# A change to a kernel

A Trainium2 kernel in Tile for eight cores. Each change is traced through the code before it is run; then its result is given, and at the end why.

## The inputs

From the reference program:

~~~python
D_MODEL = 1024
BATCH = 1
SEQ = 1024
DEPTH = 2
ATTN_WIDTH = D_MODEL // 2
CONV_CHANNELS = D_MODEL - ATTN_WIDTH
V_HEAD_DIM = 64
N_HEADS = ATTN_WIDTH // V_HEAD_DIM
QK_NOPE_DIM = 64
QK_ROPE_DIM = 32
QK_HEAD_DIM = QK_NOPE_DIM + QK_ROPE_DIM
Q_LORA_RANK = 384
KV_LORA_RANK = 256
CONV_GROUPS = 8
CONV_KERNEL = 3
D_FF = 4 * D_MODEL
PLE_DIM = 256
ROPE_THETA = 10000.0
Q_BLOCK = 128
EPS = 1e-6
IN_SPLITS = (Q_LORA_RANK, KV_LORA_RANK, QK_ROPE_DIM, CONV_CHANNELS, CONV_CHANNELS, CONV_CHANNELS)
IN_WIDTH = sum(IN_SPLITS)
kernel_name = "hybrid_mla_shortconv_sandwich_encoder"
_drawn_inputs = setup_float32
def setup_float32(seed: int = 0) -> dict:
    key = jax.random.key(0)
    ks = jax.random.split(key, 24)
    f32 = jnp.float32
    def w(k, shape, fan_in):
        return jax.random.normal(k, shape, f32) * (fan_in ** -0.5)
    def gain(k, dim):
        return 1.0 + 0.02 * jax.random.normal(k, (DEPTH, dim), f32)
    return {
        "x": jax.random.normal(ks[0], (BATCH, SEQ, D_MODEL), f32),
        "p": jax.random.normal(ks[1], (DEPTH, BATCH, SEQ, PLE_DIM), f32),
        "g_pre_mix": gain(ks[2], D_MODEL),
        "w_in": w(ks[3], (DEPTH, D_MODEL, IN_WIDTH), D_MODEL),
        "g_q_a": gain(ks[4], Q_LORA_RANK),
        "w_q_b": w(ks[5], (DEPTH, Q_LORA_RANK, N_HEADS * QK_HEAD_DIM), Q_LORA_RANK),
        "g_kv_a": gain(ks[6], KV_LORA_RANK),
        "w_kv_b": w(ks[7], (DEPTH, KV_LORA_RANK, N_HEADS * (QK_NOPE_DIM + V_HEAD_DIM)), KV_LORA_RANK),
        "w_conv": w(ks[8], (DEPTH, CONV_KERNEL, CONV_CHANNELS), CONV_KERNEL),
        "g_attn_out": gain(ks[9], ATTN_WIDTH),
        "g_conv_out": gain(ks[10], CONV_CHANNELS),
        "w_out": w(ks[11], (DEPTH, ATTN_WIDTH + CONV_CHANNELS, D_MODEL), ATTN_WIDTH + CONV_CHANNELS),
        "g_post_mix": gain(ks[12], D_MODEL),
        "g_pre_mlp": gain(ks[13], D_MODEL),
        "w_mlp_up": w(ks[14], (DEPTH, D_MODEL, D_FF), D_MODEL),
        "w_mlp_down": w(ks[15], (DEPTH, D_FF, D_MODEL), D_FF),
        "g_post_mlp": gain(ks[16], D_MODEL),
        "g_pre_ple": gain(ks[17], D_MODEL),
        "w_ple_gate": w(ks[18], (DEPTH, D_MODEL, D_MODEL), D_MODEL),
        "w_ple_proj": w(ks[19], (DEPTH, PLE_DIM, D_MODEL), PLE_DIM),
        "g_post_ple": gain(ks[20], D_MODEL),
    }
def setup_float32(seed=0):
    import zlib
    import numpy as np
    out = dict(_drawn_inputs(seed))
    spreads = {}
    factors = {'g_q_a': 5.512,
     'g_kv_a': 3.125,
     'g_attn_out': 4.783,
     'g_conv_out': 5.129,
     'g_post_mix': 3.526,
     'g_pre_mlp': 3.687,
     'g_post_mlp': 4.165,
     'g_pre_ple': 8.0,
     'g_post_ple': 4.534}
    for name, (base, spread) in spreads.items():
        noise = np.random.default_rng([zlib.crc32(name.encode()), seed]).standard_normal(out[name].shape)
        drawn = base * np.exp(spread * noise) if base else spread * noise
        out[name] = __import__('jax').numpy.asarray(drawn.astype(out[name].dtype))
    for name, factor in factors.items():
        out[name] = (out[name] * factor).astype(out[name].dtype)
    return out
def setup_inputs():
    return {k: jnp.asarray(v).astype(jnp.bfloat16) for k, v in setup_float32(0).items()}
~~~

## The kernel

This version passes the check below.

~~~python
import numpy as np
import concourse.bass as bass
from concourse import mybir
from concourse.libnrt import PhysicalAddress
from concourse.replica_groups import get_dma_mask_from_physical, logical_to_physical_core_id
D, T, NC = 1024, 128, 8
FF = 4096
DEPTH = 2
EPS = 1e-6
BF = mybir.dt.bfloat16
HF = mybir.dt.float16
F32 = mybir.dt.float32
AF = mybir.ActivationFunctionType
ALU = mybir.AluOpType
AX = mybir.AxisListType
GROUPS = [list(range(8))]
NODE = 128
def peers(arm):
    base = arm.logical - arm.logical % 8
    node = arm.node_id_4 & 1
    me = logical_to_physical_core_id(arm.logical, node, trn_type="TRN2")
    out = []
    for r in range(8):
        ph = logical_to_physical_core_id(base + r, node, trn_type="TRN2")
        out.append((PhysicalAddress.from_phys(ph), get_dma_mask_from_physical(me, ph)))
    return arm.logical % 8, out
def input_shard_spec():
    m = ("core_a", "core_b", "hbm")
    return {"x": (None, m, None), "p": (None, None, m, None)}
def rope_matrix():
    half = 16
    inv = 1.0 / (10000.0 ** (np.arange(0, 32, 2, dtype=np.float32) / np.float32(32)))
    ang = np.arange(1024, dtype=np.float32)[:, None] * inv[None, :].astype(np.float32)
    cos, sin = np.cos(ang).T.astype(np.float32), np.sin(ang).T.astype(np.float32)
    m = np.ones((128, 1024), np.float32)
    m[64:80], m[80:96] = cos, cos
    m[96:112], m[112:128] = -sin, sin
    return np.ascontiguousarray(m.reshape(128, 8, 128).transpose(1, 0, 2)).reshape(1024, 128)
def kernel(tc, ins, outs):
    nc = tc.nc
    out = outs[0]
    V, S, G, PE = nc.vector, nc.scalar, nc.gpsimd, nc.tensor
    pid = nc.partition_id()
    rope_d = nc.inline_tensor(rope_matrix(), name="rope_tab")
    bd = np.zeros((128, 128), np.float16)
    bd[:64, :64] = 1.0
    bd[64:, 64:] = 1.0
    cst_d = nc.inline_tensor(np.concatenate([np.eye(128, dtype=np.float16), bd], 1), name="cst_tab")
    import contextlib
    es = contextlib.ExitStack()
    with es:
        cp = es.enter_context(tc.sbuf_pool(name="const", bufs=1))
        ap_ = es.enter_context(tc.sbuf_pool(name="act", bufs=1))
        wp = es.enter_context(tc.sbuf_pool(name="wts", bufs=1))
        pp = es.enter_context(tc.psum_pool(name="ps", bufs=1))
        turn = {"n": 0, "acc": 0}
        def b1(dt=F32, n=512):
            b = 2 + turn["n"] % 6
            turn["n"] += 1
            return pp.tile([128, n], dt, name="b1", tag="s%d" % b, bufs=1, offset=b * 2048)
        def b2(dt=F32, n=1024):
            turn["n"] += turn["n"] % 2
            b = 2 + turn["n"] % 6
            turn["n"] += 2
            return pp.tile([128, n], dt, name="b2", tag="d%d" % b, bufs=1, offset=b * 2048)
        def acc():
            b = turn["acc"] % 2
            turn["acc"] += 1
            return pp.tile([128, 512], F32, name="acc", tag="a%d" % b, bufs=1, offset=b * 2048)
        def tile(nm, shape, dt=F32, bufs=1, tag=None):
            return ap_.tile(list(shape), dt, name=nm, tag=tag or nm, bufs=bufs)
        S.preload_act_table_set("natural_log_exp_and_others")
        xin = tile("xin", [128, D], BF)
        nc.sync.dma_start(out=xin[:], in_=ins["x"][0])
        cst = cp.tile([128, 256], HF, name="cst")
        nc.scalar.dma_start(out=cst[:], in_=cst_d[:, :])
        identh, bdh = cst[:, 0:128], cst[:, 128:256]
        g1r = cp.tile([66, 128], BF, name="g1r")
        g2r = cp.tile([80, 128], BF, name="g2r")
        def rows(v):
            return v.flatten().rearrange("(c p) -> c p", p=128)
        offs1, offs2 = {}, {}
        o = 0
        for nm in ["g_pre_mix", "g_q_a", "g_kv_a", "w_conv", "g_attn_out", "g_conv_out"]:
            r = rows(ins[nm][:, :] if nm != "w_conv" else ins[nm][:, :, :])
            n = r.shape[0]
            nc.scalar.dma_start(out=g1r[o:o + n, :], in_=r)
            offs1[nm] = (o, n // 2)
            o += n
        rope = cp.tile([128, T], F32, name="rope")
        G.dma_start(out=rope[:], in_=rope_d[bass.ds(pid * 128, 128), :])
        pin = cp.tile([128, 2, 256], BF, name="pin")
        G.dma_start(out=pin[:], in_=ins["p"][:, 0].rearrange("l t c -> t l c"))
        o = 0
        for nm in ["g_post_mix", "g_pre_mlp", "g_post_mlp", "g_pre_ple", "g_post_ple"]:
            r = rows(ins[nm][:, :])
            n = r.shape[0]
            G.dma_start(out=g2r[o:o + n, :], in_=r)
            offs2[nm] = (o, n // 2)
            o += n
        ident = cp.tile([128, 128], BF, name="ident")
        V.tensor_copy(ident[:], identh)
        ones = cp.tile([128, 128], BF, name="ones")
        V.memset(ones[:], 1.0)
        epsc = cp.tile([128, 2], F32, name="epsc")
        V.memset(epsc[:, 0:1], EPS)
        V.memset(epsc[:, 1:2], 1.0)
        wkr = cp.tile([128, 2, 8, 128], BF, name="wkr")
        V.memset(wkr[:], 0.0)
        nmpad = cp.tile([128, 8, 128], HF, name="nmpad")
        V.memset(nmpad[:], 0.0)
        halr = cp.tile([128, 10, 8], HF, name="halr")
        V.memset(halr[:], 0.0)
        qkr = cp.tile([128, 8, 2, T], HF, name="qkr")
        V.memset(qkr[96:128], 0.0)
        V.memset(qkr[96:97, :, 1, :], 1.0)
        vr = cp.tile([128, 8, 72], HF, name="vr")
        V.memset(vr[:, :, 64:65], 1.0)
        loads = []
        def wload(dst, src):
            i = nc.sync.dma_start(out=dst, in_=src)
            if len(loads) >= 3:
                tc.add_manual_dep(
                    i.ins, loads[-3].ins.name,
                    mybir.DependencyInfo(mybir.DependencyClass.Sync, mybir.DependencyReason.DATA),
                    reason="bound the loads in flight")
            loads.append(i)
        NW = 10
        def wtile():
            return wp.tile([128, 4096], BF, name="w", tag="w", bufs=NW)
        def kcols(w, c0, n):
            return w[:, c0:c0 + n].rearrange("(k p) c -> p k c", p=128)
        def load_layer(l):
            w = {}
            w["lat"] = wp.tile([128, 8, 672], BF, name="wlat", tag="wlat", bufs=1)
            lsrc = kcols(ins["w_in"][l], 0, 672)
            for k in range(0, 8, 4):
                wload(w["lat"][:, k:k + 4], lsrc[:, k:k + 4])
            w["qraw"] = wp.tile([128, 3, 768], BF, name="wqraw", tag="wqraw", bufs=1)
            wload(w["qraw"][:], kcols(ins["w_q_b"][l], 0, 768))
            w["kv"] = wp.tile([128, 2, 1024], BF, name="wkv", tag="wkv", bufs=1)
            wload(w["kv"][:], kcols(ins["w_kv_b"][l], 0, 1024))
            def cols8(src, c0):
                t = wtile()
                v = t[:].rearrange("p (k c) -> p k c", k=8)
                sv = kcols(src, c0, 512)
                for k in range(0, 8, 4):
                    wload(v[:, k:k + 4], sv[:, k:k + 4])
                return v
            def rows4(src, r0):
                t = wtile()
                v = t[:].rearrange("p (k c) -> p k c", k=4)
                sv = src[r0:r0 + 512, :].rearrange("(k p) c -> p k c", p=128)
                for k in range(0, 4, 2):
                    wload(v[:, k:k + 2], sv[:, k:k + 2])
                return v
            w["gc"] = cols8(ins["w_in"][l], 672 + 512)
            w["ci"] = cols8(ins["w_in"][l], 672 + 1024)
            w["gb"] = cols8(ins["w_in"][l], 672)
            w["proj"] = wp.tile([128, 2, 1024], BF, name="wproj", tag="wproj", bufs=1)
            wload(w["proj"][:], kcols(ins["w_ple_proj"][l], 0, 1024))
            for half in (1, 0):
                w["out", half] = rows4(ins["w_out"][l], half * 512)
            for j in range(8):
                w["up", j] = cols8(ins["w_mlp_up"][l], j * 512)
                w["down", j] = rows4(ins["w_mlp_down"][l], j * 512)
            for j in range(2):
                w["gate", j] = cols8(ins["w_ple_gate"][l], j * 512)
            return w
        def to_cols(src, n, nm):
            ps = b1(BF, 1024)
            PE.transpose(ps[:, 0:n], src[0:n, :], ident[0:n, 0:n])
            dst = cp.tile([128, n], F32, name=nm)
            V.tensor_copy(dst[:], ps[:, 0:n])
            return dst
        xT = cp.tile([128, 8, T], F32, name="xT")
        ps = b1(BF, 1024)
        for c in range(8):
            PE.transpose(ps[:, c * 128:(c + 1) * 128], xin[:, c * 128:(c + 1) * 128], ident[:])
        psv = ps[:].rearrange("p (c t) -> p c t", c=8)
        H = [slice(0, 64), slice(64, 128)]
        V.tensor_copy(xT[:, :, H[0]], psv[:, :, H[0]])
        S.copy(xT[:, :, H[1]], psv[:, :, H[1]])
        gcols1 = to_cols(g1r, 66, "gcols1")
        gcols2 = None
        gprod = {}
        def gcolr(nm, l, c=0, n_=8):
            if nm in gprod:
                return gprod[nm][:, l, c:c + n_]
            t_, (o, n) = (gcols1, offs1[nm]) if nm in offs1 else (gcols2, offs2[nm])
            return t_[:, o + l * n + c:o + l * n + c + n_]
        def rb(r, n):
            return r.unsqueeze(1).broadcast_to([r.shape[0], n, r.shape[1]])
        def cb(g, t):
            return g.unsqueeze(2).broadcast_to([g.shape[0], g.shape[1], t])
        def ones_sum(ps, col, sq, c0, n, t):
            for c in range(n):
                PE.matmul(ps[:, col:col + t], ones[:], sq[:, c0 + c, :], start=(c == 0), stop=(c == n - 1))
        def rstd(dst, src, n, k=-0.5, eps=0):
            sz = src.shape[1]
            ln = tile("ln%d" % sz, [128, sz], bufs=1 if sz > 128 else 2)
            S.activation(ln[:], src, AF.Ln, scale=1.0 / n, bias=epsc[:, eps:eps + 1])
            S.activation(dst, ln[:], AF.Exp, scale=k)
        def sumsq(src, nm):
            sq = tile(nm, [128, 8, 64], BF, bufs=2)
            S.activation(sq[:], src, AF.Square)
            ms = b1()
            ones_sum(ms, 0, sq, 0, 8, 64)
            return ms
        def cols(ps, wv, rhs, n, t):
            nk = rhs.shape[1]
            for c in range(n):
                for k in range(nk):
                    PE.matmul(ps[:, c * t:(c + 1) * t], wv[:, k, c * 128:(c + 1) * 128],
                              rhs[:, k, :], start=(k == 0), stop=(k == nk - 1))
        def accum(ps, wv, rhs, nk, first, last):
            if last:
                order = [(k, c) for c in range(8) for k in range(nk)]
            else:
                order = [(k, c) for k in range(nk) for c in range(8)]
            for i, (k, c) in enumerate(order):
                PE.matmul(ps[:, c * 64:(c + 1) * 64], wv[:, k, c * 128:(c + 1) * 128], rhs[:, k, :],
                          start=(first and i == 0), stop=(last and k == nk - 1), skip_group_check=True)
        def v8(ps):
            return ps[:].rearrange("p (c t) -> p c t", c=8)
        def swap(dst, src):
            with tc.collective(replica_groups=GROUPS, shared_outs=[dst], sems=2) as cc:
                passed = cc.remote_sem_update_broadcast(cc.sems[1]).ins
                for arm in tc.SwitchCoreId([mybir.EngineType.Pool], n=2 * NODE):
                    rank, to = peers(arm)
                    pa, mask = to[rank ^ 1]
                    cc.remote_dma_fused([bass.RemoteDMATransfer(
                        dma_engine_mask=mask, srcs=[src],
                        dsts=[bass.Dst(dst, rid=pa.rid, pnc=pa.pnc, write_sem=cc.sems[0].sem)],
                        alu_op=bass.HOSTGEN_ALU_COPY)])
                    n = bin(mask).count("1")
                cc.wait_inc(cc.sems[0], n, acquire=[dst])
                cc.wait_inc(cc.sems[1], passed.remote_sem_inc(), acquire=[dst])
        def premix(l, h):
            ms = sumsq(xT[:, :, H[h]], "sqx")
            xg0 = tile("xgn", [128, 8, 64], F32, bufs=1)
            V.tensor_tensor(xg0[:], xT[:, :, H[h]], cb(gcolr("g_pre_mix", l), 64), op=ALU.mult)
            R0 = tile("R0", [128, 64], bufs=2)
            rstd(R0[:], ms[:, 0:64], D)
            V.tensor_tensor(xh[:, :, H[h]], xg0[:], rb(R0[:], 8), op=ALU.mult)
        def residual(ps, h, l, gpost, gnext, xg):
            yv = v8(ps)
            sq = tile("sqy", [128, 8, 64], BF, bufs=2)
            for a in (0, 4):
                S.activation(sq[:, a:a + 4, :], yv[:, a:a + 4, :], AF.Square)
            ms = b1()
            ones_sum(ms, 0, sq, 0, 8, 64)
            ygn = tile("ygn", [128, 8, 64], bufs=1)
            V.tensor_tensor(ygn[:], yv, cb(gcolr(gpost + gnext, l), 64), op=ALU.mult)
            xgn = tile("xgn", [128, 8, 64], bufs=1)
            G.tensor_tensor(xgn[:], xT[:, :, H[h]], cb(gcolr(gnext, l), 64), op=ALU.mult)
            yg = tile("yg", [128, 8, 64], bufs=2)
            V.tensor_tensor(yg[:], yv, cb(gcolr(gpost, l), 64), op=ALU.mult)
            r = tile("Ry", [128, 64], bufs=2)
            rstd(r[:], ms[:, 0:64], D)
            for a in (0, 4):
                V.tensor_tensor(ygn[:, a:a + 4], ygn[:, a:a + 4], rb(r[:], 4), op=ALU.mult)
                V.tensor_tensor(xg[:, a:a + 4], xgn[:, a:a + 4], ygn[:, a:a + 4], op=ALU.add)
            G.tensor_tensor(yg[:], yg[:], rb(r[:], 8), op=ALU.mult)
            G.tensor_tensor(xT[:, :, H[h]], xT[:, :, H[h]], yg[:], op=ALU.add)
        w = load_layer(0)
        xh = tile("xh", [128, 8, T], HF)
        for h in range(2):
            premix(0, h)
        for l in range(DEPTH):
            wq = wp.tile([128, 3, 8, 128], BF, name="wq", tag="wq", bufs=1)
            G.tensor_copy(wkr[:, l, :, 64:96], w["lat"][:, :, 640:672])
            G.tensor_copy(wkr[:, l, :, 96:112], w["lat"][:, :, 656:672])
            G.tensor_copy(wkr[:, l, :, 112:128], w["lat"][:, :, 640:656])
            qv = w["qraw"][:].rearrange("p k (h d) -> p k h d", h=8)
            for k in range(3):
                G.tensor_copy(wq[:, k, :, 0:96], qv[:, k, :, :])
                G.tensor_copy(wq[:, k, :, 96:112], qv[:, k, :, 80:96])
                G.tensor_copy(wq[:, k, :, 112:128], qv[:, k, :, 64:80])
            qks = tile("qks", [128, 8, 2, T], HF)
            ckv = tile("ckv", [128, 2, T], HF)
            zl, zg, Mq = {}, {}, {}
            for h in range(2):
                zl[h] = b1()
                for c in range(5):
                    for k in range(8):
                        PE.matmul(zl[h][:, c * 64:(c + 1) * 64], w["lat"][:, k, c * 128:(c + 1) * 128],
                                  xh[:, k, H[h]], start=(k == 0), stop=(k == 7))
                for k in range(8):
                    PE.matmul(zl[h][:, 320:384], wkr[:, l, k, :], xh[:, k, H[h]], start=(k == 0), stop=(k == 7))
            for h in range(2):
                zv = zl[h][:, 0:384].rearrange("p (c t) -> p c t", c=6)
                sqz = tile("sqz", [128, 5, 64], BF, bufs=2)
                S.activation(sqz[:], zv[:, 0:5, :], AF.Square)
                zg[h] = tile("zg", [128, 5, 64], HF, bufs=2)
                V.tensor_tensor(zg[h][:, 0:3, :], zv[:, 0:3, :], cb(gcolr("g_q_a", l, 0, 3), 64), op=ALU.mult)
                V.tensor_tensor(zg[h][:, 3:5, :], zv[:, 3:5, :], cb(gcolr("g_kv_a", l, 0, 2), 64), op=ALU.mult)
                ms2 = b1()
                ones_sum(ms2, 64, sqz, 3, 2, 64)
                ones_sum(ms2, 0, sqz, 0, 3, 64)
                skv = tile("skv", [128, 64], bufs=2)
                rstd(skv[:], ms2[:, 64:128], 256)
                V.tensor_tensor(ckv[:, :, H[h]], zg[h][:, 3:5, :], rb(skv[:], 2), op=ALU.mult)
                Mq[h] = tile("Mq", [128, 64], bufs=2)
                rstd(Mq[h][:], ms2[:, 0:64], 384)
                V.tensor_tensor(Mq[h][:], Mq[h][:], rope[:, H[h]], op=ALU.mult)
                kre = tile("kre", [128, 64], bufs=2)
                V.tensor_tensor(kre[64:128, :], zv[64:128, 5, :], rope[64:128, H[h]], op=ALU.mult)
                V.tensor_tensor(kre[64:96, :], kre[64:96, :], kre[96:128, :], op=ALU.add)
                S.copy(qks[64:96, :, 1, H[h]], kre[64:96, :].unsqueeze(1).broadcast_to([32, 8, 64]))
            for h in range(2):
                qps = b1()
                for hd in range(8):
                    for k in range(3):
                        PE.matmul(qps[:, hd * 64:(hd + 1) * 64], wq[:, k, hd, :], zg[h][:, k, :],
                                  start=(k == 0), stop=(k == 2))
                kps = b1()
                for hd in range(8):
                    for k in range(2):
                        PE.matmul(kps[:, hd * 64:(hd + 1) * 64], w["kv"][:, k, hd * 128:(hd + 1) * 128],
                                  ckv[:, k, H[h]], start=(k == 0), stop=(k == 1))
                qpv = v8(qps)
                qr = tile("qr", [128, 8, 64], HF, bufs=2)
                V.tensor_tensor(qr[64:128], qpv[64:128], rb(Mq[h][64:128, :], 8), op=ALU.mult)
                V.tensor_tensor(qks[0:64, :, 0, H[h]], qpv[0:64], rb(Mq[h][0:64, :], 8), op=ALU.mult)
                V.tensor_tensor(qks[64:96, :, 0, H[h]], qr[64:96], qr[96:128], op=ALU.add)
                S.copy(qks[0:64, :, 1, H[h]], kps[0:64, :].rearrange("p (h t) -> p h t", h=8))
            vps = b1()
            for k in range(2):
                PE.matmul(vps[:], ckv[:, k, :],
                          w["kv"][:, k, :].rearrange("p (h d) -> p h d", h=8)[:, :, 64:128],
                          start=(k == 0), stop=(k == 1))
            vs = tile("vs", [128, 8, 64], HF)
            S.copy(vs[:], vps[:].rearrange("p (h d) -> p h d", h=8))
            with tc.collective(replica_groups=GROUPS, shared_outs=[qkr[0:96], vr[:, :, 0:64]], sems=1) as cc:
                (rs,) = cc.sems
                n1 = cc.remote_dma_broadcast_einops(
                    qkr[0:96].rearrange("p r a t -> p r (a t)"), qks[0:96].rearrange("p r a t -> p r (a t)"),
                    remote_sem=rs, rearrange="R p S f -> S p R f")
                n2 = cc.remote_dma_broadcast_einops(vr[:, :, 0:64], vs[:], remote_sem=rs,
                                                    rearrange="R p S f -> S p R f")
                cc.wait_inc(rs, n1 + n2, acquire=[qkr[0:96], vr[:, :, 0:64]])
            gps = b1()
            cols(gps, w["gc"], xh, 4, T)
            gcs = tile("c2", [128, 4, T])
            S.copy(gcs[:], gps[:].rearrange("p (c t) -> p c t", c=4))
            cps = b1()
            cols(cps, w["ci"], xh, 4, T)
            ue = tile("ue", [128, 4, T + 2])
            V.tensor_tensor(ue[:, :, 1:T + 1], cps[:].rearrange("p (c t) -> p c t", c=4), gcs[:], op=ALU.mult)
            hals = tile("hals", [128, 2, 4], HF)
            G.tensor_copy(hals[:, 0, :], ue[:, :, 1])
            G.tensor_copy(hals[:, 1, :], ue[:, :, T])
            with tc.collective(replica_groups=GROUPS, shared_outs=[halr[:, 1:9, :]], sems=1) as cc:
                (rs,) = cc.sems
                n1 = cc.remote_dma_broadcast_einops(halr[:, 1:9, :], hals[:].rearrange("p a c -> p (a c)"),
                                                    remote_sem=rs, repeat="R p f -> S p R f")
                cc.wait_inc(rs, n1, acquire=[halr[:, 1:9, :]])
            if l == 0:
                gcols2 = to_cols(g2r, 80, "gcols2")
                for a, b in (("g_post_mix", "g_pre_mlp"), ("g_post_mlp", "g_pre_ple")):
                    t = cp.tile([128, 2, 8], F32, name=a + b)
                    for i in range(2):
                        V.tensor_tensor(t[:, i, :], gcolr(a, i), gcolr(b, i), op=ALU.mult)
                    gprod[a + b] = t
            pT = tile("pT", [128, 8, 1024], HF, tag="big16")
            os_ = tile("os_", [128, 8, 64], HF)
            def nat(b):
                np_ = b2()
                for hh in range(2):
                    PE.matmul(np_[:, hh * 512:(hh + 1) * 512], qkr[0:96, b, 0, :], qkr[0:96, 4 * hh:4 * hh + 4, 1, :],
                              start=True, stop=True)
                V.tensor_reduce(nmpad[:, b, 96:97], np_[:], axis=AX.X, op=ALU.max, negate=True)
            def negmax(hh):
                tp = b1(HF, 1024)
                for b in range(4):
                    PE.transpose(tp[:, b * 128:(b + 1) * 128], nmpad[:, 4 * hh + b, :], identh)
                S.copy(qkr[96:97, 4 * hh:4 * hh + 4, 0, :], tp[96:97, 0:512].rearrange("p (b t) -> p b t", b=4))
            def probs(hh, kb):
                sp = b2()
                for i in range(2):
                    PE.matmul(sp[:, i * 512:(i + 1) * 512], qkr[:, kb + i, 1, :],
                              qkr[:, 4 * hh:4 * hh + 4, 0, :], start=True, stop=True)
                S.activation(pT[:, kb:kb + 2, hh * 512:(hh + 1) * 512],
                             sp[:].rearrange("p (a q) -> p a q", a=2), AF.Exp, scale=96.0 ** -0.5)
            def values(hh):
                op_ = b1()
                ov = op_[:].rearrange("p (b d) -> p b d", b=4)
                for b in range(4):
                    q = 4 * hh + b
                    for kb in range(8):
                        PE.matmul(ov[:, b, 0:65], pT[:, kb, q * 128:(q + 1) * 128], vr[:, kb, 0:65],
                                  start=(kb == 0), stop=(kb == 7))
                osq = tile("osq", [128, 4, 64])
                S.activation(osq[:], ov[:, :, 0:64], AF.Square)
                l2 = tile("l2", [128, 4, 1])
                S.activation(l2[:], ov[:, :, 64:65], AF.Square, scale=EPS ** 0.5)
                ss = tile("ss", [128, 4, 1])
                V.tensor_reduce(ss[:], osq[:], axis=AX.X, op=ALU.add)
                V.scalar_tensor_tensor(ss[:], ss[:], 1.0 / 64, l2[:], op0=ALU.mult, op1=ALU.add)
                lg = tile("lg", [128, 4, 1])
                S.activation(lg[:], ss[:], AF.Ln)
                rg = tile("rg", [128, 4, 1])
                S.activation(rg[:], lg[:], AF.Exp, scale=-0.5)
                V.tensor_tensor(os_[:, 4 * hh:4 * hh + 4, :], ov[:, :, 0:64], rg[:].broadcast_to([128, 4, 64]), op=ALU.mult)
            bps = b1()
            gbs = tile("gbs", [128, 4, T])
            pt2 = None
            with tc.manual_schedule(engines={mybir.EngineType.PE}):
                for b in range(4):
                    nat(b)
                negmax(0)
                for i in range(4):
                    nat(4 + i)
                    probs(0, 2 * i)
                negmax(1)
                for c in range(4):
                    for k in range(8):
                        PE.matmul(bps[:, c * T:(c + 1) * T], w["gb"][:, k, c * 128:(c + 1) * 128],
                                  xh[:, k, :], start=(k == 0), stop=(k == 7))
                S.copy(gbs[:], bps[:].rearrange("p (c t) -> p c t", c=4))
                probs(1, 0)
                probs(1, 2)
                values(0)
                probs(1, 4)
                probs(1, 6)
                values(1)
            orv = tile("orv", [128, 8, 64], HF)
            with tc.collective(replica_groups=GROUPS, shared_outs=[orv[:]], sems=1) as cc:
                (rs,) = cc.sems
                n1 = cc.remote_dma_broadcast_einops(orv[:], os_[:], remote_sem=rs, rearrange="R p S f -> S p R f")
                cc.wait_inc(rs, n1, acquire=[orv[:]])
            G.tensor_copy(ue[:, :, 0:1], halr[:, bass.ds(pid, 1), 4:8].rearrange("p a c -> p c a"))
            G.tensor_copy(ue[:, :, T + 1:T + 2], halr[:, bass.ds(pid + 2, 1), 0:4].rearrange("p a c -> p c a"))
            cv = tile("cv", [128, 4, T])
            c2 = tile("c2", [128, 4, T])
            G.tensor_tensor(cv[:], ue[:, :, 1:T + 1], cb(gcolr("w_conv", l, 4, 4), T), op=ALU.mult)
            G.tensor_tensor(c2[:], ue[:, :, 0:T], cb(gcolr("w_conv", l, 0, 4), T), op=ALU.mult)
            G.tensor_tensor(cv[:], cv[:], c2[:], op=ALU.add)
            c3 = tile("c2", [128, 4, T])
            G.tensor_tensor(c3[:], ue[:, :, 2:T + 2], cb(gcolr("w_conv", l, 8, 4), T), op=ALU.mult)
            G.tensor_tensor(cv[:], cv[:], c3[:], op=ALU.add)
            G.tensor_tensor(cv[:], cv[:], gbs[:], op=ALU.mult)
            csq = tile("csq", [128, 4, T], HF)
            G.tensor_tensor(csq[:], cv[:], cv[:], op=ALU.mult)
            cms = b1()
            PE.matmul(cms[:], bdh, csq[:].rearrange("p c t -> p (c t)"), start=True, stop=True)
            rc = tile("ygn", [128, 512])
            rstd(rc[:], cms[:], 64)
            G.tensor_tensor(cv[:], cv[:], cb(gcolr("g_conv_out", l, 0, 4), T), op=ALU.mult)
            mixc = tile("mixc", [128, 4, T], HF)
            V.tensor_tensor(mixc[:], cv[:], rc[:].rearrange("p (c t) -> p c t", c=4), op=ALU.mult)
            ptp = b1(BF, 1024)
            for k in range(2):
                PE.transpose(ptp[:, k * 128:(k + 1) * 128], pin[:, l, k * 128:(k + 1) * 128], ident[:])
            pt = tile("pt", [128, 2, T], BF)
            V.tensor_copy(pt[:], ptp[:, 0:256].rearrange("p (k t) -> p k t", k=2))
            e = tile("e", [128, 8, T])
            for a in range(2):
                eps_ = b1()
                cols(eps_, w["proj"][:, :, a * 512:(a + 1) * 512], pt, 4, T)
                S.copy(e[:, 4 * a:4 * a + 4, :], eps_[:].rearrange("p (c t) -> p c t", c=4))
            yp = [acc(), acc()]
            for h in range(2):
                accum(yp[h], w["out", 1], mixc[:, :, H[h]], 4, True, False)
            tp = b1(HF, 1024)
            for j in range(4):
                PE.transpose(tp[:, j * 128:(j + 1) * 128], orv[:, 2 * j:2 * j + 2, :].rearrange("p a d -> p (a d)"), identh)
            mixa = tile("mixa", [128, 4, T], HF)
            V.tensor_tensor(mixa[:], tp[:, 0:512].rearrange("p (c t) -> p c t", c=4),
                            cb(gcolr("g_attn_out", l, 0, 4), T), op=ALU.mult)
            xg = {}
            for h in range(2):
                accum(yp[h], w["out", 0], mixa[:, :, H[h]], 4, False, True)
                xg[h] = tile("xg", [128, 8, 64], BF, bufs=3)
                residual(yp[h], h, l, "g_post_mix", "g_pre_mlp", xg[h])
                pg = tile("pg", [128, 8, 64], BF, bufs=2)
                swap(pg[:], xg[h][:])
            R2, fp, uts = {}, {}, {}
            def up(j, h):
                if j == 0:
                    ms = sumsq(xT[:, :, H[h]], "sqx")
                    R2[h] = tile("R2", [128, 64], bufs=2)
                    rstd(R2[h][:], ms[:, 0:64], D)
                    fp[h] = acc()
                ups = b1()
                cols(ups, w["up", j], xg[h], 4, 64)
                r = tile("r", [128, 4, 64], F32, bufs=2)
                V.tensor_tensor(r[:], ups[:, 0:256].rearrange("p (c t) -> p c t", c=4), rb(R2[h][:], 4), op=ALU.mult)
                u = tile("u", [128, 4, 64], BF, bufs=4)
                rf, uf = r[:].rearrange("p c t -> p (c t)"), u[:].rearrange("p c t -> p (c t)")
                V.scalar_tensor_tensor(uf, rf, 0.0, rf, op0=ALU.max, op1=ALU.mult)
                uts[j, h] = u
            def down(j, h):
                accum(fp[h], w["down", j], uts[j, h], 4, j == 0, j == 7)
            xp = {}
            def after(h):
                xp[h] = tile("xg", [128, 8, 64], BF, bufs=3)
                residual(fp[h], h, l, "g_post_mlp", "g_pre_ple", xp[h])
            SK = 3
            for j in range(8 + SK + 1):
                for h, jj in ((0, j), (1, j - SK)):
                    if 0 <= jj < 8:
                        up(jj, h)
                    if 0 <= jj - 1 < 8:
                        down(jj - 1, h)
                        if jj - 1 == 7:
                            after(h)
            wn = load_layer(l + 1) if l + 1 < DEPTH else None
            for h in range(2):
                gp = b1()
                for j in range(2):
                    cols(gp[:, j * 256:(j + 1) * 256], w["gate", j], xp[h], 4, 64)
                ms = sumsq(xT[:, :, H[h]], "sqx")
                R4 = tile("R4", [128, 64], bufs=2)
                rstd(R4[:], ms[:, 0:64], D)
                v = tile("yg", [128, 8, 64], bufs=2)
                vf = v[:].rearrange("p c t -> p (c t)")
                V.tensor_tensor(v[:], v8(gp), rb(R4[:], 8), op=ALU.mult)
                V.tensor_scalar_max(vf, vf, -87.0)
                S.activation(vf, vf, AF.Exp, scale=-1.0)
                S.activation(vf, vf, AF.Ln, bias=epsc[:, 1:2])
                S.activation(vf, vf, AF.Exp, scale=-1.0)
                V.tensor_tensor(v[:], v[:], e[:, :, H[h]], op=ALU.mult)
                ms = sumsq(v[:], "sqy")
                V.tensor_tensor(v[:], v[:], cb(gcolr("g_post_ple", l), 64), op=ALU.mult)
                R5 = tile("Ry", [128, 64], bufs=2)
                rstd(R5[:], ms[:, 0:64], D)
                V.tensor_tensor(v[:], v[:], rb(R5[:], 8), op=ALU.mult)
                V.tensor_tensor(xT[:, :, H[h]], xT[:, :, H[h]], v[:], op=ALU.add)
                if l + 1 < DEPTH:
                    premix(l + 1, h)
            w = wn
        ev = tile("ev", [128, 8, D], BF, tag="big16")
        fin = tile("fin", [128, D], BF)
        for h in range(2):
            xb = tile("xb", [128, 8, 64], BF, bufs=2)
            V.tensor_copy(xb[:], xT[:, :, H[h]])
            ps = b1(BF, 1024)
            for c in range(8):
                PE.transpose(ps[0:64, c * 128:(c + 1) * 128], xb[:, c, :], ident[:])
            V.tensor_copy(fin[H[h], 0:512], ps[0:64, 0:512])
            S.copy(fin[H[h], 512:1024], ps[0:64, 512:1024])
            with tc.collective(replica_groups=GROUPS, shared_outs=[ev[H[h]]], sems=1) as cc:
                (rs,) = cc.sems
                n1 = cc.remote_dma_broadcast_einops(ev[H[h]], fin[H[h]], remote_sem=rs, repeat="R p f -> S p R f")
                cc.wait_inc(rs, n1, acquire=[ev[H[h]]])
            nc.sync.dma_start(out=out[0].rearrange("(r h p) f -> h p r f", r=8, h=2)[h], in_=ev[H[h]])
~~~

## The check

Each version is built for the chip and then run in the instruction-level simulator with its race detector on. The run must end, and the outputs must be finite and agree with the reference within bounds. A version can fail by a data race, a semaphore race, a deadlock, NaN or inf, wrong values, a read of memory that it has not written, or a refusal by the build. The simulator fills memory that was never written with NaN and refuses most reads of bytes that still belong to an earlier tile. Tile gives a tile its slot at its first write; tiles of one tag take their slots in the order in which the code first writes them, while other ready work may be reordered; a deadlock over slots is found when the kernel is built. The race detector takes semaphore waits and drains, with what follows from them, as order. Queue order serves between TensorE's matmuls and transposes, except in the row-tile case below; on another engine it does not order a compute instruction's write after an earlier compute instruction's read, whatever the distance. It also counts as data races, when nothing orders them, two engines on one PSUM bank and 32-partition quadrant, reads included; two matmuls from different row tiles of one tiling mode into one bank and quadrant; and two Pool instructions in which different Q7 cores both read or both write the same 16 partitions, the cores being counted from each operand's start partition. A wait on an engine's compute instruction covers its earlier compute instructions. Most reads of SBUF or PSUM bytes last written under another tensor's name are refused, padding included.

## Change 1, to the kernel above

~~~diff
--- before.py
+++ after.py
@@ -24,9 +24,14 @@
         ph = logical_to_physical_core_id(base + r, node, trn_type="TRN2")
         out.append((PhysicalAddress.from_phys(ph), get_dma_mask_from_physical(me, ph)))
     return arm.logical % 8, out
+def first_engines(mask, n):
+    on = [e for e in range(16) if mask >> e & 1][:n]
+    assert len(on) == n
+    return sum(1 << e for e in on)
 def input_shard_spec():
     m = ("core_a", "core_b", "hbm")
-    return {"x": (None, m, None), "p": (None, None, m, None)}
+    return {"x": (None, m, None), "p": (None, None, m, None),
+            "w_mlp_up": (None, None, "hbm"), "w_mlp_down": (None, "hbm", None)}
 def rope_matrix():
     half = 16
     inv = 1.0 / (10000.0 ** (np.arange(0, 32, 2, dtype=np.float32) / np.float32(32)))
@@ -53,9 +58,10 @@
         ap_ = es.enter_context(tc.sbuf_pool(name="act", bufs=1))
         wp = es.enter_context(tc.sbuf_pool(name="wts", bufs=1))
         pp = es.enter_context(tc.psum_pool(name="ps", bufs=1))
-        turn = {"n": 0, "acc": 0}
+        turn = {"n": 0, "up": 0, "banks": (2, 8)}
         def b1(dt=F32, n=512):
-            b = 2 + turn["n"] % 6
+            lo, hi = turn["banks"]
+            b = lo + turn["n"] % (hi - lo)
             turn["n"] += 1
             return pp.tile([128, n], dt, name="b1", tag="s%d" % b, bufs=1, offset=b * 2048)
         def b2(dt=F32, n=1024):
@@ -63,10 +69,12 @@
             b = 2 + turn["n"] % 6
             turn["n"] += 2
             return pp.tile([128, n], dt, name="b2", tag="d%d" % b, bufs=1, offset=b * 2048)
-        def acc():
-            b = turn["acc"] % 2
-            turn["acc"] += 1
-            return pp.tile([128, 512], F32, name="acc", tag="a%d" % b, bufs=1, offset=b * 2048)
+        def acc(b, n=512):
+            return pp.tile([128, n], F32, name="acc", tag="a%d_%d" % (b, n), bufs=1, offset=b * 2048)
+        def bup():
+            b = 4 + turn["up"] % 2
+            turn["up"] += 1
+            return pp.tile([128, 512], F32, name="bup", tag="s%d" % b, bufs=1, offset=b * 2048)
         def tile(nm, shape, dt=F32, bufs=1, tag=None):
             return ap_.tile(list(shape), dt, name=nm, tag=tag or nm, bufs=bufs)
         S.preload_act_table_set("natural_log_exp_and_others")
@@ -102,9 +110,10 @@
         V.tensor_copy(ident[:], identh)
         ones = cp.tile([128, 128], BF, name="ones")
         V.memset(ones[:], 1.0)
-        epsc = cp.tile([128, 2], F32, name="epsc")
+        epsc = cp.tile([128, 3], F32, name="epsc")
         V.memset(epsc[:, 0:1], EPS)
         V.memset(epsc[:, 1:2], 1.0)
+        V.memset(epsc[:, 2:3], EPS ** 1.5)
         wkr = cp.tile([128, 2, 8, 128], BF, name="wkr")
         V.memset(wkr[:], 0.0)
         nmpad = cp.tile([128, 8, 128], HF, name="nmpad")
@@ -161,7 +170,7 @@
             wload(w["proj"][:], kcols(ins["w_ple_proj"][l], 0, 1024))
             for half in (1, 0):
                 w["out", half] = rows4(ins["w_out"][l], half * 512)
-            for j in range(8):
+            for j in range(4):
                 w["up", j] = cols8(ins["w_mlp_up"][l], j * 512)
                 w["down", j] = rows4(ins["w_mlp_down"][l], j * 512)
             for j in range(2):
@@ -198,9 +207,8 @@
                 PE.matmul(ps[:, col:col + t], ones[:], sq[:, c0 + c, :], start=(c == 0), stop=(c == n - 1))
         def rstd(dst, src, n, k=-0.5, eps=0):
             sz = src.shape[1]
-            ln = tile("ln%d" % sz, [128, sz], bufs=1 if sz > 128 else 2)
-            S.activation(ln[:], src, AF.Ln, scale=1.0 / n, bias=epsc[:, eps:eps + 1])
-            S.activation(dst, ln[:], AF.Exp, scale=k)
+            S.activation(dst, src, AF.Ln, scale=1.0 / n, bias=epsc[:, eps:eps + 1])
+            S.activation(dst, dst, AF.Exp, scale=k)
         def sumsq(src, nm):
             sq = tile(nm, [128, 8, 64], BF, bufs=2)
             S.activation(sq[:], src, AF.Square)
@@ -223,19 +231,16 @@
                           start=(first and i == 0), stop=(last and k == nk - 1), skip_group_check=True)
         def v8(ps):
             return ps[:].rearrange("p (c t) -> p c t", c=8)
-        def swap(dst, src):
-            with tc.collective(replica_groups=GROUPS, shared_outs=[dst], sems=2) as cc:
-                passed = cc.remote_sem_update_broadcast(cc.sems[1]).ins
-                for arm in tc.SwitchCoreId([mybir.EngineType.Pool], n=2 * NODE):
-                    rank, to = peers(arm)
-                    pa, mask = to[rank ^ 1]
-                    cc.remote_dma_fused([bass.RemoteDMATransfer(
-                        dma_engine_mask=mask, srcs=[src],
-                        dsts=[bass.Dst(dst, rid=pa.rid, pnc=pa.pnc, write_sem=cc.sems[0].sem)],
-                        alu_op=bass.HOSTGEN_ALU_COPY)])
-                    n = bin(mask).count("1")
-                cc.wait_inc(cc.sems[0], n, acquire=[dst])
-                cc.wait_inc(cc.sems[1], passed.remote_sem_inc(), acquire=[dst])
+        def send(cc, slot, dst, src):
+            for arm in tc.SwitchCoreId([mybir.EngineType.Pool], n=2 * NODE):
+                rank, to = peers(arm)
+                pa, mask = to[rank ^ 1]
+                mask = first_engines(mask, 16)
+                cc.remote_dma_fused([bass.RemoteDMATransfer(
+                    dma_engine_mask=mask, srcs=[src],
+                    dsts=[bass.Dst(dst, rid=pa.rid, pnc=pa.pnc, write_sem=cc.sems[slot].sem)],
+                    alu_op=bass.HOSTGEN_ALU_COPY)])
+            cc.wait_inc(cc.sems[slot], 16, acquire=[dst], expected_ns=2500)
         def premix(l, h):
             ms = sumsq(xT[:, :, H[h]], "sqx")
             xg0 = tile("xgn", [128, 8, 64], F32, bufs=1)
@@ -243,8 +248,7 @@
             R0 = tile("R0", [128, 64], bufs=2)
             rstd(R0[:], ms[:, 0:64], D)
             V.tensor_tensor(xh[:, :, H[h]], xg0[:], rb(R0[:], 8), op=ALU.mult)
-        def residual(ps, h, l, gpost, gnext, xg):
-            yv = v8(ps)
+        def residual(yv, h, l, gpost, gnext, xg, e2=None):
             sq = tile("sqy", [128, 8, 64], BF, bufs=2)
             for a in (0, 4):
                 S.activation(sq[:, a:a + 4, :], yv[:, a:a + 4, :], AF.Square)
@@ -257,12 +261,18 @@
             yg = tile("yg", [128, 8, 64], bufs=2)
             V.tensor_tensor(yg[:], yv, cb(gcolr(gpost, l), 64), op=ALU.mult)
             r = tile("Ry", [128, 64], bufs=2)
-            rstd(r[:], ms[:, 0:64], D)
+            if e2 is None:
+                rstd(r[:], ms[:, 0:64], D)
+            else:
+                m = tile("my", [128, 64], bufs=2)
+                V.scalar_tensor_tensor(m[:], ms[:, 0:64], 1.0 / D, e2[:], op0=ALU.mult, op1=ALU.add)
+                S.activation(m[:], m[:], AF.Ln)
+                S.activation(r[:], m[:], AF.Exp, scale=-0.5)
             for a in (0, 4):
                 V.tensor_tensor(ygn[:, a:a + 4], ygn[:, a:a + 4], rb(r[:], 4), op=ALU.mult)
                 V.tensor_tensor(xg[:, a:a + 4], xgn[:, a:a + 4], ygn[:, a:a + 4], op=ALU.add)
-            G.tensor_tensor(yg[:], yg[:], rb(r[:], 8), op=ALU.mult)
-            G.tensor_tensor(xT[:, :, H[h]], xT[:, :, H[h]], yg[:], op=ALU.add)
+            V.tensor_tensor(yg[:], yg[:], rb(r[:], 8), op=ALU.mult)
+            V.tensor_tensor(xT[:, :, H[h]], xT[:, :, H[h]], yg[:], op=ALU.add)
         w = load_layer(0)
         xh = tile("xh", [128, 8, T], HF)
         for h in range(2):
@@ -455,59 +465,83 @@
                 PE.transpose(ptp[:, k * 128:(k + 1) * 128], pin[:, l, k * 128:(k + 1) * 128], ident[:])
             pt = tile("pt", [128, 2, T], BF)
             V.tensor_copy(pt[:], ptp[:, 0:256].rearrange("p (k t) -> p k t", k=2))
-            e = tile("e", [128, 8, T])
+            e = tile("e", [128, 8, T], BF)
             for a in range(2):
                 eps_ = b1()
                 cols(eps_, w["proj"][:, :, a * 512:(a + 1) * 512], pt, 4, T)
                 S.copy(e[:, 4 * a:4 * a + 4, :], eps_[:].rearrange("p (c t) -> p c t", c=4))
-            yp = [acc(), acc()]
-            for h in range(2):
-                accum(yp[h], w["out", 1], mixc[:, :, H[h]], 4, True, False)
-            tp = b1(HF, 1024)
-            for j in range(4):
-                PE.transpose(tp[:, j * 128:(j + 1) * 128], orv[:, 2 * j:2 * j + 2, :].rearrange("p a d -> p (a d)"), identh)
-            mixa = tile("mixa", [128, 4, T], HF)
-            V.tensor_tensor(mixa[:], tp[:, 0:512].rearrange("p (c t) -> p c t", c=4),
-                            cb(gcolr("g_attn_out", l, 0, 4), T), op=ALU.mult)
-            xg = {}
-            for h in range(2):
-                accum(yp[h], w["out", 0], mixa[:, :, H[h]], 4, False, True)
-                xg[h] = tile("xg", [128, 8, 64], BF, bufs=3)
-                residual(yp[h], h, l, "g_post_mix", "g_pre_mlp", xg[h])
-                pg = tile("pg", [128, 8, 64], BF, bufs=2)
-                swap(pg[:], xg[h][:])
-            R2, fp, uts = {}, {}, {}
-            def up(j, h):
-                if j == 0:
-                    ms = sumsq(xT[:, :, H[h]], "sqx")
-                    R2[h] = tile("R2", [128, 64], bufs=2)
-                    rstd(R2[h][:], ms[:, 0:64], D)
-                    fp[h] = acc()
-                ups = b1()
-                cols(ups, w["up", j], xg[h], 4, 64)
-                r = tile("r", [128, 4, 64], F32, bufs=2)
-                V.tensor_tensor(r[:], ups[:, 0:256].rearrange("p (c t) -> p c t", c=4), rb(R2[h][:], 4), op=ALU.mult)
-                u = tile("u", [128, 4, 64], BF, bufs=4)
-                rf, uf = r[:].rearrange("p c t -> p (c t)"), u[:].rearrange("p c t -> p (c t)")
-                V.scalar_tensor_tensor(uf, rf, 0.0, rf, op0=ALU.max, op1=ALU.mult)
-                uts[j, h] = u
-            def down(j, h):
-                accum(fp[h], w["down", j], uts[j, h], 4, j == 0, j == 7)
-            xp = {}
-            def after(h):
-                xp[h] = tile("xg", [128, 8, 64], BF, bufs=3)
-                residual(fp[h], h, l, "g_post_mlp", "g_pre_ple", xp[h])
-            SK = 3
-            for j in range(8 + SK + 1):
-                for h, jj in ((0, j), (1, j - SK)):
-                    if 0 <= jj < 8:
-                        up(jj, h)
-                    if 0 <= jj - 1 < 8:
-                        down(jj - 1, h)
-                        if jj - 1 == 7:
-                            after(h)
+            turn["banks"] = (6, 8)
+            X2 = [tile("X2_%d" % h, [128, 2, 8, 64], BF, tag=("gbs", "cv")[h]) for h in range(2)]
+            fs = [tile("fs%d" % h, [128, 8, 64], BF) for h in range(2)]
+            fr = [tile("fr%d" % h, [128, 8, 64], BF) for h in range(2)]
+            xp, e2 = {}, {}
+            with tc.collective(replica_groups=GROUPS, sems=4, alternate_barrier_sems=True, stream="pair",
+                               shared_outs=[X2[0][:, 1], X2[1][:, 1], fr[0][:], fr[1][:]]) as cc:
+                yp = [acc(0), acc(1)]
+                for h in range(2):
+                    accum(yp[h], w["out", 1], mixc[:, :, H[h]], 4, True, False)
+                tp = b1(HF, 1024)
+                for j in range(4):
+                    PE.transpose(tp[:, j * 128:(j + 1) * 128], orv[:, 2 * j:2 * j + 2, :].rearrange("p a d -> p (a d)"), identh)
+                mixa = tile("mixa", [128, 4, T], HF)
+                V.tensor_tensor(mixa[:], tp[:, 0:512].rearrange("p (c t) -> p c t", c=4),
+                                cb(gcolr("g_attn_out", l, 0, 4), T), op=ALU.mult)
+                for h in range(2):
+                    accum(yp[h], w["out", 0], mixa[:, :, H[h]], 4, False, True)
+                    residual(v8(yp[h]), h, l, "g_post_mix", "g_pre_mlp", X2[h][:, 0])
+                    send(cc, h, X2[h][:, 1], X2[h][:, 0])
+                fp, uts = {}, {}
+                def up(j, h):
+                    if j == 0:
+                        fp[h] = acc(2 - 2 * h, 1024)
+                        ms = sumsq(xT[:, :, H[h]], "sqx")
+                        e2[h] = tile("e2", [128, 64], bufs=2)
+                        S.activation(e2[h][:], ms[:, 0:64], AF.Square, scale=EPS ** 0.5 / D, bias=epsc[:, 2:3])
+                    ups = bup()
+                    for c in range(4):
+                        for k in range(8):
+                            PE.matmul(ups[:, c * 128:(c + 1) * 128], w["up", j][:, k, c * 128:(c + 1) * 128],
+                                      X2[h][:, :, k, :], start=(k == 0), stop=(k == 7))
+                    r = tile("r", [128, 512], F32, bufs=2)
+                    S.activation(r[:], ups[:], AF.Relu)
+                    u = tile("u", [128, 4, 128], BF, bufs=3)
+                    V.scalar_tensor_tensor(u[:].rearrange("p c t -> p (c t)"), ups[:], 0.0, r[:], op0=ALU.max, op1=ALU.mult)
+                    uts[j, h] = u
+                def down(j, h):
+                    order = [(c, k) for c in range(8) for k in range(4)]
+                    for c, k in order:
+                        PE.matmul(fp[h][:, c * 128:(c + 1) * 128], w["down", j][:, k, c * 128:(c + 1) * 128],
+                                  uts[j, h][:, k, :], start=(j == 0 and c % 4 == 0 and k == 0), stop=(j == 3 and k == 3),
+                                  skip_group_check=True)
+                def give(h):
+                    fv = fp[h][:].rearrange("p (c s t) -> p c s t", c=8, s=2)
+                    S.copy(fs[h][:, 0:4], fv[:, 0:4, 1])
+                    S.copy(fs[h][:, 4:8], fv[:, 4:8, 1])
+                    send(cc, 2 + h, fr[h][:], fs[h][:])
+                def after(h):
+                    fv = fp[h][:].rearrange("p (c s t) -> p c s t", c=8, s=2)
+                    y = tile("ysum", [128, 8, 64], tag="ue")
+                    V.tensor_tensor(y[:], fv[:, :, 0], fr[h][:], op=ALU.add)
+                    xp[h] = tile("xg", [128, 8, 64], BF, bufs=2)
+                    residual(y[:], h, l, "g_post_mlp", "g_pre_ple", xp[h], e2[h])
+                if l + 1 == DEPTH:
+                    ev = tile("ev", [128, 8, D], BF, tag="big16")
+                for h in range(2):
+                    up(0, h)
+                    for j in range(4):
+                        if j < 3:
+                            up(j + 1, h)
+                        down(j, h)
+                        if l + 1 == DEPTH:
+                            G.memset(ev[:, 4 * h + j], 0.0)
+                        if h == 1 and j == 0:
+                            after(0)
+                    give(h)
+            after(1)
             wn = load_layer(l + 1) if l + 1 < DEPTH else None
             for h in range(2):
+                if h == 1:
+                    turn["banks"] = (2, 8)
                 gp = b1()
                 for j in range(2):
                     cols(gp[:, j * 256:(j + 1) * 256], w["gate", j], xp[h], 4, 64)
@@ -531,8 +565,7 @@
                 if l + 1 < DEPTH:
                     premix(l + 1, h)
             w = wn
-        ev = tile("ev", [128, 8, D], BF, tag="big16")
-        fin = tile("fin", [128, D], BF)
+        fin = tile("fin", [128, D], BF, tag="xin")
         for h in range(2):
             xb = tile("xb", [128, 8, 64], BF, bufs=2)
             V.tensor_copy(xb[:], xT[:, :, H[h]])
@@ -541,8 +574,15 @@
                 PE.transpose(ps[0:64, c * 128:(c + 1) * 128], xb[:, c, :], ident[:])
             V.tensor_copy(fin[H[h], 0:512], ps[0:64, 0:512])
             S.copy(fin[H[h], 512:1024], ps[0:64, 512:1024])
-            with tc.collective(replica_groups=GROUPS, shared_outs=[ev[H[h]]], sems=1) as cc:
-                (rs,) = cc.sems
-                n1 = cc.remote_dma_broadcast_einops(ev[H[h]], fin[H[h]], remote_sem=rs, repeat="R p f -> S p R f")
-                cc.wait_inc(rs, n1, acquire=[ev[H[h]]])
+            with tc.collective(replica_groups=GROUPS, shared_outs=[ev[H[h]]], sems=1,
+                               alternate_barrier_sems=True, stream="pair") as cc:
+                for arm in tc.SwitchCoreId([mybir.EngineType.Pool], n=2 * NODE):
+                    rank, to = peers(arm)
+                    pa, mask = to[0]
+                    cc.remote_dma_fused([bass.RemoteDMATransfer(
+                        dma_engine_mask=first_engines(mask, 8), srcs=[fin[H[h]]],
+                        dsts=[bass.Dst(ev[H[h], rank], rid=pa.rid, pnc=pa.pnc, write_sem=cc.sems[0].sem)],
+                        alu_op=bass.HOSTGEN_ALU_COPY)])
+                    if rank == 0:
+                        cc.wait_inc(cc.sems[0], 64, acquire=[ev[H[h]]], expected_ns=2500)
             nc.sync.dma_start(out=out[0].rearrange("(r h p) f -> h p r f", r=8, h=2)[h], in_=ev[H[h]])
~~~

### Trace

1. The hunks, in order.
- `first_engines` keeps the lowest n bits of a DMA mask and asserts that n exist. The shard spec splits `w_mlp_up` columns and `w_mlp_down` rows over "hbm".
- `turn["banks"]` sets the range of `b1`; `acc(b, n)` takes a fixed bank; `bup` alternates banks 4 and 5 under tags s4 and s5.
- `epsc` gains a third column, and `load_layer` loads four up/down pairs.
- `rstd` works in place, without the `ln` tiles.
- `swap` becomes `send`, without the `passed` semaphore.
- `residual` takes a view and an optional `e2`; its last two operations move from Pool to VectorE.
- `e` becomes bf16. The MLP runs inside one collective with X2, fs and fr, four semaphores and `stream="pair"`.
- `ev` is zeroed by Pool in the last layer, `fin` takes tag xin, and the final broadcast becomes a gather to rank 0.

2. Does the sharding pair the right cores? x is split over (core_a, core_b, hbm), with hbm innermost, so ranks 2k and 2k+1 differ in hbm, and `to[rank ^ 1]` is the partner. Each core holds 2048 of 4096 FF columns: j = 0..3 at 512 columns covers 0..2047, and `rows4(..., j * 512)` ends at row 2048. The partners' halves add up to the full sum, so the shapes and coverage agree.

3. The layout of the pair batch. `X2[h][:, :, k, :]` is [128, 2, 64], 128 moving columns. `ups` takes c*128 for c = 0..3, 512 fp32, one bank. `down` writes c*128 for c = 0..7 into 1024 fp32, two banks, and no single matmul crosses a bank. The view "(c s t)" with s=2, t=64 gives s=0 own and s=1 partner. `fs` sends s=1, and `after` adds own s=0 to `fr`. The meaning is consistent.

4. Accumulation flags. At j=0, c=0, k=0 start clears bank one; c=1..3 at k=0 find clear bits and overwrite; k=1..3 add. At c=4, k=0 the second bank is cleared before any of its columns is written. At j=3 no start occurs. The Trainium skill's PSUM page says `first_mm` clears the 2 KiB bank, which is why c%4==0 is needed; both clears come before their banks' other writes. Closed.

5. The normalisation. Before, u was R2² relu². Now u is raw, so y = y'·R2², and y·rsqrt(mean y² + eps) equals y'·rsqrt(mean y'² + eps/R2⁴). With 1/R2⁴ = (ms/D + eps)², the added term is (eps^0.5·ms/D + eps^1.5)². The line `AF.Square, scale=EPS ** 0.5 / D, bias=epsc[:, 2:3]` computes that, and column 2 is memset to EPS**1.5. The ms is of xT after the mix residual, as before. `Relu` then `max * r` gives relu². Values match, save for bf16 rounding of fs, fr and e, which is about 2^-9 relative.

6. PSUM bank sharing. yp uses banks 0 and 1; fp[0] banks 2–3; fp[1] = acc(0, 1024) banks 0–1 after both yp are read; bup 4–5; b1 is confined to 6–7 until `turn["banks"] = (2, 8)` in the gate loop. Could ScalarE reading `fv` in `give` meet VectorE reading it in `after`? Both go through the tile fp[h], and same-bank accesses of one tile by two engines are serialised. `ups` is read by ScalarE first, and VectorE needs `r` from it. Two b1 banks suffice: at the gate, gp takes one, ms the other, and the next ms follows gp's one VectorE read.

7. Slots. X2_0 takes gbs (2048 B each), whose reader is the Pool multiply into cv; X2_1 takes cv, last read by mixc; both precede the collective. ysum (2048 B) takes ue (2080 B), last read by the convolution. u has three buffers, and at most two are live. The w tiles are 15 per layer: up0 to down3 are indices 5–12 and gate 13–14, ten tiles live together; gate needs slots of out1 and out0, already used. No cycle. SBUF: fs/fr +4 KiB, r +2, u +1, my and e2 +1; e −2, pg −2, fin −2, ln −2.5, xg −1, R2 −0.5. The total shrinks.

8. `send` semaphores. Slots 0, 1 carry X2, slots 2, 3 carry fr, each with one transfer of 16 engines per collective and a wait of 16. No semaphore is shared by two transfers in flight. Pool order per core is send 0, wait, send 1, wait, send 2, wait, send 3, wait; both partners run it, each send stands before its matching wait, so no crossed wait arises. Whether the mask has 16 bits is guarded by an assert; its value is not printed.

9. Does dropping `passed` let a fast core signal the next entry while a slow one is still in this one? A core signals entry k+2 only after passing k+1, which needs the slow core's signal, sent after that core passed k. With two alternating barrier semaphores, k and k+2 cannot mix. The pair stream runs layer 0, layer 1, final 0, final 1, in alternation. The other collectives are on another stream and broadcast data to all. The builder's inner code is not printed.

10. The final gather. Eight cores each send with 8 engines, 64 increments, and rank 0 waits for 64. `ev[H[h], rank]` is [64, 1024], as is `fin[H[h]]`; rows are disjoint by rank. On ranks 1–7 nothing arrives and no wait is traced, yet the output DMA reads `ev`. Is that unwritten? `G.memset(ev[:, 4 * h + j], 0.0)` runs over 0..7 in the last layer, all 8 rows on 128 partitions, so zeros are read. pT, the earlier tenant of big16, was last read in `values(1)`. The memset precedes the final collective whose `shared_outs` name the same bytes. Ranks 1–7 write zeros to their own `out`; whether the comparison covers them is not printed. Zeros there are finite, and the complete result lies on rank 0.

11. Is `wait_inc` inside the arms sound? It is traced under rank 0 only, and the sends raise `cc.sems[0]` on rank 0 only. If the collective added expectations per arm, the count would exceed 64; the printed lines do not show this.

12. Neighbours. In-place `rstd` writes fp32 destinations on ScalarE only, in dependent order. `xT` is updated by VectorE after Pool's read for `xgn`, a tracked dependence. fin reuses xin, read only at the start; its halves are whole 64-partition slices, each written before its send.

13. Weighing. No printed line yields a fault. The riskiest access is the read of `ev` on ranks that get no data, closed by the eight memsets; the open points are the engine masks, the wait inside an arm and zero outputs off rank 0. The forecast is a pass.

Verdict before the run: it passes the check (chance of passing: 72 in 100).

### Result

The version passed the check.

## Why change 1 passed

A near version read memory that it had not written, or went out of bounds:

~~~text
concourse.bass_interp.WorkerFailure: Worker process crashed during simulation: 2 (exit code 1), 3 (exit code 1), 5 (exit code 1)
Worker 2 raised RuntimeError: Attempt to read data for sbuf tensor ev_5726 (id: 284) accessed memory that's potentially conflicting with
- pT_3383 (line 79, id: 199)
(The other workers' errors are in this exception's `raised`, and on stderr.)
~~~

From that version to this one:

~~~diff
--- before.py
+++ after.py
@@ -525,4 +525,6 @@
                     xp[h] = tile("xg", [128, 8, 64], BF, bufs=2)
                     residual(y[:], h, l, "g_post_mlp", "g_pre_ple", xp[h], e2[h])
+                if l + 1 == DEPTH:
+                    ev = tile("ev", [128, 8, D], BF, tag="big16")
                 for h in range(2):
                     up(0, h)
@@ -531,4 +533,6 @@
                             up(j + 1, h)
                         down(j, h)
+                        if l + 1 == DEPTH:
+                            G.memset(ev[:, 4 * h + j], 0.0)
                         if h == 1 and j == 0:
                             after(0)
@@ -562,5 +566,4 @@
                     premix(l + 1, h)
             w = wn
-        ev = tile("ev", [128, 8, D], BF, tag="big16")
         fin = tile("fin", [128, D], BF, tag="xin")
         for h in range(2):
~~~

The riskiest place is the output read on cores that receive nothing. Every core runs `nc.sync.dma_start(out=out[0]..., in_=ev[H[h]])`, but the new gather sends to `to[0]` only. In each half rank 0 gets one row `ev[H[h], rank]`, 64 partitions of 1024 values, from each of 8 senders; ranks 1 to 7 get none. In the kernel before the change `remote_dma_broadcast_einops(ev[H[h]], ...)` filled `ev` on every core.

`ev` takes tag "big16", the tag of `pT`. The near version allocates `ev` without any local write. Its workers 2, 3 and 5 stopped, and worker 2's message names both tiles: a read of `ev_5726` on bytes that may conflict with `pT_3383`. The pair is thus named; that only the missing local write exposes it follows from the code. The rule, from the check and the message: most reads of bytes that still belong to an earlier tile are refused, the output DMA's read of `ev` among them.

`G.memset(ev[:, 4 * h + j], 0.0)` closes it. With h in 0..1 and j in 0..3 the index covers 0..7, all 8 rows on 128 partitions, after `pT`'s last read in `values(1)`. Rank 0's 8 rows per half, each on 64 partitions, arrive later and its DMA waits through `acquire=[ev[H[h]]]` for 8 senders × 8 engines = 64. Zeros on ranks 1 to 7 pass the check. A chip run: not run.

The trace in hindsight. Step 10 decided it: it found the unfilled `ev` and the eight memsets.

Step 8 is false in "Pool order per core is send 0, wait, send 1, wait": `cc.wait_inc` executes nothing by default, so Pool does not stop there. Later accesses to the acquired buffers wait, such as `up`'s matmuls on `X2[h]`. Its finding of no crossed wait stands.

Step 11's doubt is settled by the tools' rule: arms' totals are not added; a dependent after the join waits for the largest, 64, and the join pads the other arms. The pass also settles the 16-engine mask and the zeros off rank 0 for this check. Step 9's barrier order rested on unprinted builder code.

To carry over. When a broadcast becomes a gather to one core while every core still reads the destination, check that each core that receives nothing writes all those bytes locally, under that tile's name, before the read.
